# A change to a kernel

A Trainium2 kernel in raw Bass. Each change is traced through the code before it is run; then its result is given, and at the end why.

## The inputs

From the reference program:

~~~python
D_MODEL = 1024
BATCH = 1
SEQ = 256
DEPTH = 2
N_EVEN = (DEPTH + 1) // 2
N_ODD = DEPTH // 2
D_PLE = 256
D_FF = 2816
EPS = 1e-6
N_NORMS = 5
NEG_BIG = -1e30
F_MIN = 1e-6
LB_MAX = 0.999
A_HEADS = 8
A_HEAD_DIM = 64
A_WIDTH = A_HEADS * A_HEAD_DIM
A_CHUNK = 128
B_HEADS = 4
B_KEY_DIM = 128
B_VAL_DIM = 128
B_KW = B_HEADS * B_KEY_DIM
B_VW = B_HEADS * B_VAL_DIM
B_CHUNK = 64
EVEN_IN = 2 * A_WIDTH + 2 * B_KW + 2 * B_VW
EVEN_OUT = A_WIDTH + B_VW
C_HEADS = 8
C_NOPE = 128
C_ROPE = 64
C_V = 128
C_QK = C_NOPE + C_ROPE
Q_LORA = 384
KV_LORA = 256
ODD_IN = Q_LORA + KV_LORA + C_ROPE
ATTN_BLOCK = 128
ROPE_THETA = 10000.0
ATTN_SCALE = C_QK ** -0.5
DEPTH_2 = 1
ATTN_HEADS = 6
ATTN_HEAD_DIM = 64
ATTN_WIDTH = ATTN_HEADS * ATTN_HEAD_DIM
MOBA_BLOCK = 256
MOBA_TOPK = 3
MOBA_QUERY_CHUNK = 64
SSD_HEADS = 6
SSD_HEAD_DIM = 64
SSD_WIDTH = SSD_HEADS * SSD_HEAD_DIM
SSD_GROUPS = 2
SSD_STATE = 128
SSD_CONV = 4
SSD_CHUNK = 128
XBC_WIDTH = SSD_WIDTH + 2 * SSD_GROUPS * SSD_STATE
def setup_inputs(seed=0):
    out = dict(first_inputs(seed))
    for name, value in second_inputs(seed + 1).items():
        if name != "x":
            out[name + "_2"] = value
    return out
def setup_inputs(seed=0):
    import zlib
    import numpy as np
    out = dict(_drawn_inputs(seed))
    spreads = {}
    factors = {'gmlp_v_norm': 8.0,
     'gmlp_b_s': 8.0,
     'hgrn_out_norm': 8.0,
     'mla_q_a_norm': 8.0,
     'mla_kv_a_norm': 8.0,
     'mla_q_norm': 8.0,
     'mla_k_norm': 8.0,
     'conv_b_2': 7.12,
     'd_skip_2': 23.657,
     'ssd_norm_2': 15.111,
     'norm_ffn_2': 2.918,
     'norm_mix_2': 3.086,
     'dt_bias_2': 2.812,
     'a_log_2': 3.428,
     'pool_scale_2': 8.0}
    for name, (base, spread) in spreads.items():
        noise = np.random.default_rng([zlib.crc32(name.encode()), seed]).standard_normal(out[name].shape)
        drawn = base * np.exp(spread * noise) if base else spread * noise
        out[name] = __import__('jax').numpy.asarray(drawn.astype(out[name].dtype))
    for name, factor in factors.items():
        out[name] = (out[name] * factor).astype(out[name].dtype)
    return out
~~~

## The kernel

This version passes the check below. Parts that the changes do not touch are left out, as marked.

~~~python
import math
from contextlib import ExitStack
import concourse.bass as bass
from concourse import mybir
class Steps:
    def __init__(self, sem, names, calls=1):
        self.sem, self.names, self.calls, self.said = sem, names, calls, 0
    def after(self, name, call=0):
        return call * len(self.names) + self.names.index(name) + 1
    def done(self, instruction, name, call=0):
        self.said += 1
        assert self.said == self.after(name, call), (name, self.names[(self.said - 1) % len(self.names)])
        instruction.then_inc(self.sem, 1)
def build_block(nc, io, out):
    f32, f32r, i32 = mybir.dt.float32, mybir.dt.float32r, mybir.dt.int32
    ALU, ACT, AX = mybir.AluOpType, mybir.ActivationFunctionType, mybir.AxisListType
    P = 128
    T, D = io["x"].shape[1:]
    TT = T // P
    KT = D // P
# ... lines 21 to 28 left out
    PLAN = ["ffn", "even", "ffn", "ple", "ffn", "mla", "ffn", "ple", "hybrid", "ffn"]
# ... lines 30 to 48 left out
    with ExitStack() as stack:
# ... lines 50 to 58 left out
        hth = sb("hth", [P, KT, T], f32r)
        htl = sb("htl", [P, KT, T], f32r)
# ... lines 61 to 94 left out
        def bank(b, w=512):
            return ps[:, b, 0:w]
# ... lines 97 to 102 left out
        weights_used = sem("weights_used")
# ... lines 104 to 110 left out
        x_ready = sem("x_ready")
        half_ready = sem("half_ready")
# ... lines 113 to 159 left out
        def split_high(act, n):
            if n < 2:
                act.wait_ge(first_loaded[n], 32)
                nc.scalar.activation(first_part(wh, n, 0), first_part(raw, n, 0), ACT.Copy).then_inc(first_high, 1)
                act.wait_ge(raw_loaded[n], 32)
                nc.scalar.activation(first_part(wh, n, 1), first_part(raw, n, 1), ACT.Copy).then_inc(high_ready, 1)
# ... lines 166 to 194 left out
        def product(o, xh, xl, a, b, first, last):
            nc.tensor.matmul(o, xh, b, start=first, stop=False)
            nc.tensor.matmul(o, xh, a, start=False, stop=False)
            return nc.tensor.matmul(o, xl, a, start=False, stop=last)
        def by_rows(outs, k, n, kk, w, first, last, off=0, cols_n=None):
            c = cols_n or w
            a, b = wh[:, n % RING, kk * w + off:kk * w + off + c], wl[:, n % RING, kk * w + off:kk * w + off + c]
            for tt in range(TT):
                m = product(outs[tt], hth[:, k, tt * P:(tt + 1) * P], htl[:, k, tt * P:(tt + 1) * P], a, b, first, last)
            return m
        def by_columns(o, k, n, kk, w, off, first, last):
            c = kk * w + off
            a, b = wh[:, n % RING, c:c + P], wl[:, n % RING, c:c + P]
            nc.tensor.matmul(o, b, hth[:, k, :], start=first, stop=False)
            nc.tensor.matmul(o, a, hth[:, k, :], start=False, stop=False)
            return nc.tensor.matmul(o, a, htl[:, k, :], start=False, stop=last)
        def project_out(pe, s, c, n, by_halves=True, rest=None, order=(0, 1, 2, 3)):
            for j in range(4):
# ... lines 213 to 217 left out
                for i, (kk, half, tt) in enumerate(pieces):
                    k, at = 2 * order[j] + kk, kk * D + half * 512
                    m = product(bank(4 + 2 * tt + half), hth[:, k, tt * P:(tt + 1) * P], htl[:, k, tt * P:(tt + 1) * P],
                                wh[:, (n + j) % RING, at:at + 512], wl[:, (n + j) % RING, at:at + 512], j + kk == 0, j + kk == 4)
                    if j == 3 and i == 3:
                        m.then_inc(half_ready if by_halves else tile_ready, 1)
# ... lines 224 to 264 left out
        def turn_x(pe, s, b, to):
            if s == 0:
                pe.wait_ge(x_loaded, 16 * TT)
            else:
                pe.wait_ge(x_ready, 4 * (s - 1) + (3 + b // 2 if PLAN[s - 1] == "ple" else 2 * (b // 2 + 1)))
            turn_bank(b, KT, x, to)
        def turn_act(act, s, c, n_k, gain=None, banks=(0, 1, 2, 3), dst=None, part=None, order=(0, 1, 2, 3)):
            dst = hth if dst is None else dst
            for i in range(*(part or (0, (n_k + 1) // 2))):
                b = order[i]
                act.wait_ge(turned, bank_base[s][c] + i + 1)
                for k in range(2 * b, min(2 * b + 2, n_k)):
                    o = (k % 2) * T
                    g = 1.0 if gain is None else cols[:, gain + k:gain + k + 1]
                    m = nc.scalar.activation(dst[:, k, :], ps[:, banks[b], o:o + T], ACT.Copy, scale=g)
                m.then_inc(cols_high, 1)
        def turn_dve(dve, s, c, n_k, gain=None, banks=(0, 1, 2, 3), dst=None, dst_h=None, part=None, order=(0, 1, 2, 3)):
            dst = htl if dst is None else dst
            dst_h = hth if dst_h is None else dst_h
            for i in range(*(part or (0, (n_k + 1) // 2))):
                b = order[i]
                dve.wait_ge(cols_high, bank_base[s][c] + i + 1)
                for k in range(2 * b, min(2 * b + 2, n_k)):
                    o = (k % 2) * T
                    g = 1.0 if gain is None else cols[:, gain + k:gain + k + 1]
                    m = nc.vector.scalar_tensor_tensor(out=dst[:, k, :], in0=ps[:, banks[b], o:o + T], scalar=g,
                                                       in1=dst_h[:, k, :].bitcast(f32), op0=ALU.mult, op1=ALU.subtract)
                m.then_inc(cols_low, 1)
        def turn_tile(pe, s, tt, u):
            pe.wait_ge(x_ready, 4 * (s - 1) + 2 * tt + u + 1)
# ... lines 295 to 297 left out
        def tile_act(act, s, tt, u, gain):
            act.wait_ge(turned, bank_base[s][0] + 2 * tt + u + 1)
            for k in range(4 * u, 4 * u + 4):
                m = nc.scalar.activation(hth[:, k, tt * P:(tt + 1) * P], ps[:, 4 + 2 * tt + u, (k % 4) * P:(k % 4 + 1) * P], ACT.Copy,
                                         scale=cols[:, gain + k:gain + k + 1])
            m.then_inc(cols_high, 1)
        def tile_dve(dve, s, tt, u, gain):
            dve.wait_ge(cols_high, bank_base[s][0] + 2 * tt + u + 1)
            for k in range(4 * u, 4 * u + 4):
                m = nc.vector.scalar_tensor_tensor(out=htl[:, k, tt * P:(tt + 1) * P], in0=ps[:, 4 + 2 * tt + u, (k % 4) * P:(k % 4 + 1) * P],
                                                   scalar=cols[:, gain + k:gain + k + 1], in1=hth[:, k, tt * P:(tt + 1) * P].bitcast(f32),
# ... lines 309 to 312 left out
        def norm_act(act, s, gain, banks=(0, 1, 2, 3)):
            if s == 0:
                turn_act(act, s, 0, KT, gain, banks, part=(0, 1))
                act_ahead.through(act, 0)
                turn_act(act, s, 0, KT, gain, banks, part=(1, 3))
                act_ahead.through(act, 1)
                turn_act(act, s, 0, KT, gain, banks, part=(3, 4))
            elif gain is not None:
                turn_act(act, s, 0, KT, gain, banks, part=(0, 2))
                act_ahead.through(act, base[s] + 1)
                turn_act(act, s, 0, KT, gain, banks, part=(2, 4))
            if s == 0:
                act.wait_ge(x_loaded, 16 * TT)
            else:
                act.wait_ge(x_ready, 4 * s)
# ... lines 328 to 330 left out
        def norm_tiles_act(act, s, gain):
            for u in range(2):
                tile_act(act, s, 1, u, gain)
            nc.scalar.activation(xn[:, 1, :], x[:, 1, :], ACT.Square, scale=1 / math.sqrt(D),
                                 accum_out=mean_sq[:, 1:2]).then_inc(sq_ready, 1)
        def norm_pool(pool, s):
            for tt in range(TT):
                pool.wait_ge(sq_ready, TT * s + tt + 1)
# ... lines 339 to 344 stand in the diff
                dve_ahead.through(dve, 0)
                turn_dve(dve, s, 0, KT, gain, banks, part=(1, 3))
# ... lines 347 to 353 stand in the diff
            eng.wait_ge(rstd_ready, TT * (s + 1))
        def rms_diagonals(dve, s, r):
            rms(dve, s)
# ... lines 357 to 368 left out
        def add_result(dve, s, scale):
            following = base[s] + SLOTS_OF[PLAN[s]]
            dve_ahead.through(dve, following)
            for half in range(2):
                if half == 0:
                    dve.wait_ge(half_ready, len([p for p in PLAN[:s] if p != "ple"]) + 1)
                else:
                    dve.wait_ge(weights_used, base[s] + SLOTS_OF[PLAN[s]])
                for tt in range(TT):
# ... lines 378 to 383 stand in the diff
            d = w_down.rearrange("(k p) n -> p k n", p=P)
            def gate_up(slot, half, c0):
                v = raw_view(slot, 4, 2 * HC)
# ... lines 387 to 391 left out
            for j in range(2):
                if n == 0:
                    for i, (part, loaded) in enumerate(((slice(0, 2), first_loaded[j]), (slice(2, 4), raw_loaded[j]))):
                        for dst, src in gate_up(j, j, 0):
                            sp.dma_start(dst[:, part, :], src[:, part, :]).then_inc(loaded, 16)
# ... lines 397 to 409 left out
        def ffn_pe(pe, n, s, f):
            def gate_up(place, k, b=0):
                m = by_rows([bank(b), bank(b + 1)], k, place, k % 4, 2 * HC, k == 0, k == KT - 1)
                if k % 4 == 3:
                    m.then_inc(weights_used, 1)
            def down(place, first, last, halfway=None):
# ... lines 416 to 419 left out
                for i, (kk, tt, half) in enumerate(pieces):
                    at = kk * D + half * 512
                    m = product(bank(4 + 2 * tt + half), h[:, tt, kk * P:(kk + 1) * P], l[:, tt, kk * P:(kk + 1) * P],
# ... lines 423 to 426 left out
                    elif last and i == 3:
                        m.then_inc(half_ready, 1)
# ... lines 429 to 431 left out
            def turn_product(b=2):
                for tt in range(TT):
                    for kk in range(2):
                        at = tt * HC + kk * P
# ... lines 436 to 443 stand in the diff
                for b in range(4):
                    if s == 0 and b % 2 == 0:
                        for _ in range(8 if b == 0 else 0):
# ... lines 447 to 453 left out
                    if b == 0 and s > 0:
                        turn_x(pe, s, 2, FFN_BANKS[2])
                        turn_x(pe, s, 3, FFN_BANKS[3])
            def first_by_tiles(pe):
                turn_tile(pe, s, 0, 0)
                turn_tile(pe, s, 0, 1)
                for tt in range(TT):
                    for u in range(2):
# ... lines 462 to 464 left out
                        for kk in range(4):
                            k, at = 4 * u + kk, kk * 2 * HC
                            m = product(bank(tt), hth[:, k, tt * P:(tt + 1) * P], htl[:, k, tt * P:(tt + 1) * P],
                                        wh[:, r, at:at + 2 * HC], wl[:, r, at:at + 2 * HC], k == 0, k == KT - 1)
# ... lines 469 to 516 left out
        def ffn_act(act, n, s, f):
# ... lines 518 to 528 left out
            def high(c):
                act.wait_ge(blocks_moved, c * 16 + f * (NCH - 2) * 16)
                nc.scalar.activation(prod_tiles(prod_h), moved_tiles, ACT.Copy).then_inc(prod_high, 1)
            def high_turned(i, b, to):
                act.wait_ge(prod_turned, 2 * f + i)
                nc.scalar.activation(to[:, :, :], bank(b).rearrange("p (t k) -> p t k", t=TT), ACT.Copy)\
                  .then_inc(prod_high, 1)
            def split(c, j):
# ... lines 537 to 539 left out
                nc.scalar.activation(wh[:, r, :], raw[:, r, :], ACT.Copy).then_inc(high_ready, 1)
            if after_ple(s):
                norm_tiles_act(act, s, FFN_GAIN[f])
            else:
                norm_act(act, s, FFN_GAIN[f], FFN_BANKS)
# ... lines 545 to 571 left out
            if s + 1 in ple_of:
                turn_act(act, s + 1, 0, 2, dst=p_high, banks=(3,))
            act_ahead.before(act, n + FFN_SLOTS - 1)
        def ffn_dve(dve, n, s, f):
# ... lines 576 to 585 left out
            def low(c):
                dve.wait_ge(prod_high, c + (f * NCH + 1))
                nc.vector.tensor_tensor(prod_tiles(prod_l), moved_tiles, prod_tiles(prod_h).bitcast(f32),
                                        ALU.subtract).then_inc(prod_low, 1)
# ... lines 590 to 598 left out
            if after_ple(s):
                for u in range(2):
                    tile_dve(dve, s, 1, u, FFN_GAIN[f])
# ... lines 602 to 629 left out
        FFN_BANKS = (2, 3, 4, 6)
# ... lines 631 to 633 left out
        FFN_GAIN = [GAINS, GAINS + 2 * KT, GAINS + 5 * KT, GAINS + 7 * KT, FFN2]
        fs = {s: PLAN[:s].count("ffn") for s in range(len(PLAN))}
# ... lines 636 to 705 left out
        def ple_act(act, s, l):
# ... lines 707 to 719 left out
            def squares(tt):
                act.wait_ge(ple_vector.sem, ple_vector.after(f"product{tt}", l))
# ... lines 722 to 742 left out
        def ple_dve(dve, s, l):
# ... lines 744 to 750 left out
            def gain(tt):
                dve.wait_ge(ple_vector.sem, ple_vector.after(f"product{tt}", l))
                ple_vector.done(nc.vector.tensor_tensor(gained[:, tt, :], xn[:, tt, :], gain_row[:, :], ALU.mult), f"gained{tt}", l)
            def add(tt):
                dve.wait_ge(ple_rstd.sem, ple_rstd.after(f"rstd{tt}", l))
                dve.wait_ge(ple_vector.sem, ple_vector.after(f"gained{tt}", l))
                for half in range(2):
                    o = slice(half * 512, (half + 1) * 512)
                    nc.vector.scalar_tensor_tensor(out=x[:, tt, o], in0=gained[:, tt, o], scalar=ple_rs[:, tt:tt + 1],
                                                   in1=x[:, tt, o], op0=ALU.mult, op1=ALU.add).then_inc(x_ready, 1)
# ... lines 761 to 842 left out
        def even_pe(pe, s):
# ... lines 844 to 855 left out
            for b in range(4):
                turn_x(pe, s, b, b)
# ... lines 858 to 903 left out
            def under_g(k):
# ... lines 905 to 913 left out
                if k == 5:
# ... lines 915 to 917 left out
                    turn_bank(0, KT, xn, TURN_BANKS[0])
                    turn_bank(1, KT, xn, TURN_BANKS[1])
# ... lines 920 to 938 left out
            def out_piece(k, tt, half):
                r, at = (n + 12 + k // 2) % RING, (k % 2) * D + half * 512
                return product(bank(4 + 2 * tt + half), hth[:, k, tt * P:(tt + 1) * P], htl[:, k, tt * P:(tt + 1) * P],
                               wh[:, r, at:at + 512], wl[:, r, at:at + 512], k == 0, k == KT - 1)
# ... lines 943 to 946 left out
            out_piece(0, 0, 0)
            turned_by(pe, s, 1, 2)
            out_piece(0, 0, 1)
            output(1)
            pe.wait_ge(EV_ACT.sem, EV_ACT.after("g"))
            for tt, k in ((1, 0), (0, 1), (1, 1)):
                for half in range(2):
                    m = out_piece(k, tt, half)
            m.then_inc(weights_used, 1)
            for j in range(1, 4):
                take_slot(pe, n + 12 + j)
                turned_by(pe, s, 1, j + 1)
                pieces = [(kk, half, tt) for kk in range(2) for half in range(2) for tt in range(TT)]
# ... lines 960 to 965 stand in the diff
                        turn_bank(2, KT, xn, TURN_BANKS[2])
                        turn_bank(3, KT, xn, TURN_BANKS[3])
                    if j == 3 and i == 3:
                        m.then_inc(half_ready, 1)
                m.then_inc(weights_used, 1)
        def even_act(act, s):
            n = base[s]
            act.wait_ge(x_ready, 4 * (s - 1))
            act.dma_start(e_w, io["gmlp_w_s"][0].rearrange("h t s -> t h s")).then_inc(w_loaded, 16)
            norm_act(act, s, GAINS + KT)
# ... lines 976 to 996 left out
            EV_ACT.done(scaled_rows(e_v, 4, ACT.Copy), "v")
# ... lines 998 to 1001 left out
            EV_ACT.done(nc.scalar.activation(e_wt, ps[:, 2:4, :], ACT.Copy), "w_cols")
            act_ahead.through(act, n + 10)
            act.wait_ge(EV_PE.sem, EV_PE.after("keys_turned"))
            EV_ACT.done(nc.scalar.activation(e_keys, ps[:, 1:3, :], ACT.Copy), "keys")
# ... lines 1006 to 1009 left out
            turn_act(act, s, 1, KT, part=(0, 2), banks=TURN_BANKS)
# ... lines 1011 to 1013 left out
            for tt in range(TT):
                act.wait_ge(EV_PE.sem, EV_PE.after(f"o{tt}"))
                EV_ACT.done(nc.scalar.activation(e_o[:, tt, :], bank(2 + tt), ACT.Copy), f"o_copied{tt}")
# ... lines 1017 to 1020 left out
            turn_act(act, s, 1, KT, part=(2, 4), banks=TURN_BANKS)
# ... lines 1022 to 1042 left out
        def even_dve(dve, s):
            n = base[s]
            norm_dve(dve, s, GAINS + KT)
# ... lines 1046 to 1159 left out
        MH, NOPE, ROPE, QL, KVL = 8, 128, 64, 384, 256
# ... lines 1161 to 1167 left out
        m_krot = ar(TT * MH * ROPE, "p (t h d) -> p t h d", t=TT, h=MH)
        m_v = ar(TT * MH * NOPE, "p (t h d) -> p t h d", t=TT, h=MH)
        m_qt = ar(MH * T, "p (h t) -> p h t", h=MH)
        m_kt = ar(MH * T, "p (h t) -> p h t", h=MH)
        m_qrt = ar(MH // 2 * T, "p (h t) -> p h t", h=MH // 2)
        m_krt = ar(MH // 2 * T, "p (h t) -> p h t", h=MH // 2)
# ... lines 1174 to 1180 left out
        m_ss = ar(2 * TT * MH, "p (a t h) -> p a t h", a=2, t=TT)
        m_rs = ar(2 * TT * MH, "p (a t h) -> p a t h", a=2, t=TT)
# ... lines 1183 to 1191 left out
        m_ksq = xn[:, :, :].rearrange("p t (h d) -> p t h d", h=MH)
        ML_PE = Steps(sem("mla_pe"), ["k_turned0", "k_rope_turned0", "q_turned0", "scores0", "scores1", "q_turned1", "k_turned1",
# ... lines 1194 to 1196 left out
                      + [v for h in range(3, MH) for v in [f"turned{h}", f"rows_turned{h - 1}"] + [f"scores{h + 2}"] * (h + 2 < MH)
                         + [f"output{h}"]] + [f"rows_turned{MH - 1}"])
        ML_ACT = Steps(sem("mla_act"), ["sin", "c0", "c_sq_q", "c1", "c_sq_kv", "q0", "q_sq0", "k0", "k_sq0", "v0", "v1", "q1", "k_sq1",
                                        "q_sq1", "k_cols0", "q_cols0", "q2", "q_sq2", "q_cols1", "probs0", "q3", "probs1", "columns0",
                                        "k_cols1", "q_cols2", "q_cols3", "columns1", "row_high0", "probs2", "q_sq3"]
                       + [v for h in range(2, MH) for v in [f"columns{h}", f"row_high{h - 1}"] + [f"probs{h + 1}"] * (h + 1 < MH)]
                       + [f"row_high{MH - 1}"])
        ML_DVE = Steps(sem("mla_dve"), ["angles", "k_rotated", "q_rope0", "q_squares0", "k_squares0", "k_scaled0", "k_rope0", "k1",
# ... lines 1205 to 1208 left out
                       + [v for h in range(3, MH) for v in [f"row_low{h - 1}"] + [f"max{h + 2}"] * (h + 2 < MH) + [f"rows{h}"]]
                       + [f"row_low{MH - 1}"])
# ... lines 1211 to 1230 left out
        def mla_pe(pe, s):
# ... lines 1232 to 1236 left out
            for b in range(4):
                turn_x(pe, s, b, b)
            rows_product(pe, n, [bank(4), bank(5)], first_of=s)
            take_slot(pe, n + 2)
            for k in range(KT):
                m = by_rows([bank(6, 192), bank(7, 192)], k, n + 2, k, 192, k == 0, k == KT - 1)
# ... lines 1243 to 1270 left out
            def turn_k(g, banks, rope_bank):
                after_dve(f"k_scaled{g}")
                for h in range(4 * g, 4 * g + 4):
                    for tt in range(TT):
                        at = (h % 2) * T + tt * P
                        m = nc.tensor.transpose(ps[:, banks[h % 4 // 2], at:at + P], m_k[:, tt, h, :], ident[:, :])
# ... lines 1277 to 1322 left out
                m = nc.tensor.matmul(ps[:, 1, P:2 * P], m_probs_t[:, 2 * P:3 * P], m_v[:, 1, h, :], start=False, stop=True)
                ML_PE.done(m, f"output{h}")
            def turn_rows(h):
                after_dve(f"rows{h}")
# ... lines 1327 to 1345 stand in the diff
            after_act("q1")
            q_product(2, n + 7)
            after_act("q_cols0")
            after_dve("q_rope_cols0")
# ... lines 1350 to 1368 left out
            for h in range(2, MH):
# ... lines 1370 to 1373 left out
                else:
                    turn_rows(h - 1)
                    if h + 2 < MH:
                        scores(h + 2)
                out_product(h - 2, 0)
# ... lines 1379 to 1387 stand in the diff
                act.wait_ge(ML_PE.sem, ML_PE.after(name))
            norm_act(act, s, GAINS + (5 + 1) * KT)
            rms(act, s)
# ... lines 1391 to 1394 left out
            ML_ACT.done(scaled_rows(m_c[:, :, 0:512], 4, ACT.Copy), "c0")
            turn_act(act, s, 1, 5, QA, banks=(0, 1, 6), part=(0, 2))
# ... lines 1397 to 1405 left out
            scaled_rows(m_c[:, :, 512:640], 6, ACT.Copy, 128)
            for tt in range(TT):
                m = nc.scalar.activation(m_kr[:, tt, :], ps[:, 6 + tt, 128:192], ACT.Copy, scale=rstd[:, tt:tt + 1])
# ... lines 1409 to 1412 left out
            turn_act(act, s, 1, 5, QA, banks=(0, 1, 6), part=(2, 3))
            def q_rows(c):
                act.wait_ge(weights_used, n + 4 if c == 0 else n + 6 + c)
                for tt in range(TT):
                    m = nc.scalar.activation(m_q[:, tt, 2 * c:2 * c + 2, :], ps[:, Q_BANKS[c] + tt, 0:384].rearrange("p (h d) -> p h d", h=2),
                                             ACT.Copy, scale=m_crs[:, tt:tt + 1])
# ... lines 1419 to 1433 left out
            for tt in range(TT):
                m = nc.scalar.activation(m_k[:, tt, 0:4, :], kv(0)[:, tt, :, 0:NOPE], ACT.Copy, scale=m_crs[:, TT + tt:TT + tt + 1])
# ... lines 1436 to 1438 left out
            for tt in range(TT):
                m = nc.scalar.activation(m_v[:, tt, 0:4, :], kv(0)[:, tt, :, NOPE:2 * NOPE], ACT.Copy, scale=m_crs[:, TT + tt:TT + tt + 1])
# ... lines 1441 to 1443 left out
            for dst, part in ((m_k, slice(0, NOPE)), (m_v, slice(NOPE, 2 * NOPE))):
                m = nc.scalar.activation(dst[:, 0, 4:8, :], kv(4)[:, 0, :, part], ACT.Copy, scale=m_crs[:, TT:TT + 1])
# ... lines 1446 to 1452 left out
            def k_cols(g, b0, b1):
                after_pe(f"k_turned{g}")
                for j, b in enumerate((b0, b1)):
                    m = nc.scalar.activation(m_kt[:, 4 * g + 2 * j:4 * g + 2 * j + 2, :].rearrange("p h t -> p (h t)"), bank(b), ACT.Copy,
                                             scale=cols[:, KN:KN + 1])
                ML_ACT.done(m, f"k_cols{g}")
            def q_cols(c, b):
                after_pe(f"q_turned{min(c, 2)}")
                ML_ACT.done(nc.scalar.activation(m_qt[:, 2 * c:2 * c + 2, :].rearrange("p h t -> p (h t)"), bank(b), ACT.Copy,
# ... lines 1462 to 1468 left out
            def columns(h):
# ... lines 1470 to 1472 left out
                ML_ACT.done(nc.scalar.activation(m_probs_t, bank(0, 3 * P), ACT.Copy), f"columns{h}")
            def row_high(h):
                after_pe(f"rows_turned{h}")
                ML_ACT.done(nc.scalar.activation(hth[:, h, :], ps[:, 1, T:2 * T], ACT.Copy), f"row_high{h}")
# ... lines 1477 to 1494 left out
            for h in range(2, MH):
                columns(h)
                row_high(h - 1)
                if h + 1 < MH:
# ... lines 1499 to 1502 left out
            row_high(MH - 1)
# ... lines 1504 to 1526 left out
        def mla_dve(dve, s):
# ... lines 1528 to 1532 left out
            norm_dve(dve, s, GAINS + (5 + 1) * KT)
# ... lines 1534 to 1543 left out
            rest, part = 2 * math.pi, 6.28125
            for _ in range(3):
                dve_link(dve, nc.vector.scalar_tensor_tensor(out=m_ang, in0=m_n, scalar=-part, in1=m_ang, op0=ALU.mult, op1=ALU.add))
                rest -= part
                part = math.ldexp(round(math.ldexp(rest, 20)), -20) if _ == 0 else rest
# ... lines 1549 to 1664 left out
            for h in range(3, MH):
                row_low(h - 1)
                if h + 2 < MH:
# ... lines 1668 to 1672 left out
            row_low(MH - 1)
# ... lines 1674 to 1719 left out
        HA_ACT = Steps(sem("hyb_attn_act"), ["probs0", "columns0", "probs1", "columns1", "probs2", "columns2", "row_high0", "probs3",
                                             "columns3", "probs4", "columns4", "row_high1", "probs5", "columns5", "ssd_high",
                                             "rest_high"])
        HA_DVE = Steps(sem("hyb_attn_dve"), ["max0", "max1", "max2", "rows0", "max3", "rows1", "y_squares", "max4", "row_low0", "rows2",
                                             "max5", "rows3", "row_low1", "rows4", "y_rows", "rows5", "ssd_low", "rest_low"])
# ... lines 1725 to 1735 left out
        def hybrid_pe(pe, s):
            n = base[s]
            for b in range(4):
                turn_x(pe, s, b, b)
# ... lines 1740 to 1792 left out
            def turn_qk(ks, banks, name):
                for i, k in enumerate(ks):
                    for tt in range(TT):
                        at = (i % 2) * T + tt * P
                        m = nc.tensor.transpose(ps[:, banks[i // 2], at:at + P], h_u[:, tt, k * P:(k + 1) * P], ident[:, :])
# ... lines 1798 to 1820 left out
            turn_qk((4, 5), (2,), "k_turned")
            pe.wait_ge(HY_DVE.sem, HY_DVE.after("pool_low"))
            for g in range(SG):
                c = slice(g * SR * SD, (g + 1) * SR * SD)
# ... lines 1825 to 1833 stand in the diff
            def attn_scores(h):
                for qt in range(TT):
                    c0, w = qt * P, (qt + 1) * P
                    m = nc.tensor.matmul(ps[:, h % 2, c0:c0 + w], hyb_q(h, 0)[:, qt * P:(qt + 1) * P], hyb_q(h, 1)[:, 0:w],
                                         start=True, stop=True)
                HA_PE.done(m, f"scores{h}")
            def attn_turn(h):
                pe.wait_ge(HA_ACT.sem, HA_ACT.after(f"probs{h}"))
# ... lines 1842 to 1844 left out
            def attn_output(h):
                pe.wait_ge(HA_ACT.sem, HA_ACT.after(f"columns{h}"))
                if h in (2, 4):
                    pe.wait_ge(HA_DVE.sem, HA_DVE.after(f"row_low{h // 2 - 1}"))
                elif h > 0:
                    pe.wait_ge(HA_DVE.sem, HA_DVE.after(f"rows{h - 1}"))
# ... lines 1851 to 1857 left out
            def attn_rows(j):
                pe.wait_ge(HA_DVE.sem, HA_DVE.after(f"rows{2 * j + 1}"))
# ... lines 1860 to 1864 left out
            out_piece(6, 0)
# ... lines 1866 to 1869 left out
            out_piece(6, 1)
            attn_turn(0)
            attn_scores(2)
            out_piece(7, 0)
# ... lines 1874 to 1880 left out
            out_piece(7, 1).then_inc(weights_used, 1)
# ... lines 1882 to 1885 left out
            out_piece(0, 0)
# ... lines 1887 to 1889 left out
            out_piece(0, 1)
            attn_output(4)
            attn_turn(5)
            out_piece(1, 0)
            attn_output(5)
            pe.wait_ge(HA_DVE.sem, HA_DVE.after("y_rows"))
            HA_PE.done(turn_rows((4, 5), 0), "ssd_turned")
            out_piece(1, 1).then_inc(weights_used, 1)
            pe.wait_ge(HA_DVE.sem, HA_DVE.after("rows5"))
            HA_PE.done(turn_rows((2, 3), 1), "rest_turned")
            pe.wait_ge(HA_DVE.sem, HA_DVE.after("ssd_low"))
            take_slot(pe, n + 14)
            for k in (4, 5):
                for half in range(2):
                    m = out_piece(k, half)
# ... lines 1905 to 1916 stand in the diff
            HY_ACT.done(nc.scalar.activation(h_ea, a_log[:, :], ACT.Exp), "ea")
            rms(act, s)
            act_ahead.before(act, n + 5)
            act.wait_ge(weights_used, n + 6)
            for tt in range(TT):
                m = nc.scalar.activation(h_prow[:, tt, :], ps[:, 4 + tt, SH:SH + HC], ACT.Copy, scale=rstd[:, tt:tt + 1])
# ... lines 1923 to 1930 left out
            HY_ACT.done(scaled_rows(h_u[:, :, 1024:1536], 0, ACT.Copy), "u2")
# ... lines 1932 to 1934 left out
            nc.scalar.activation(h_xs, ps[:, 2:4, 0:3 * P], ACT.Copy)
            HY_ACT.done(nc.scalar.activation(h_b, ps[:, 2:4, 3 * P:4 * P], ACT.Copy), "xs_rows")
# ... lines 1937 to 1940 left out
            HY_ACT.done(scaled_rows(h_u[:, :, 0:512], 4, ACT.Copy), "u0")
# ... lines 1942 to 1947 left out
            HY_ACT.done(nc.scalar.activation(h_qkt[:, 0:4, :], ps[:, 0:2, :], ACT.Copy), "qk_cols")
            act.wait_ge(weights_used, n + 12)
            HY_ACT.done(scaled_rows(h_u[:, :, 512:1024], 6, ACT.Copy), "u1")
            act.wait_ge(HY_PE.sem, HY_PE.after("pool_turned"))
            HY_ACT.done(nc.scalar.activation(hth[:, 6:8, :].rearrange("p k t -> p (k t)"), bank(3), ACT.Copy), "pool_high")
            act.wait_ge(HY_PE.sem, HY_PE.after("k_turned"))
            HY_ACT.done(nc.scalar.activation(h_qkt[:, 4:6, :].rearrange("p k t -> p (k t)"), bank(2), ACT.Copy), "k_cols")
            act_ahead.through(act, n + 14)
            def probs(h):
                act.wait_ge(HA_DVE.sem, HA_DVE.after(f"max{h}"))
# ... lines 1958 to 1960 left out
                HA_ACT.done(m, f"probs{h}")
            def columns(h):
                act.wait_ge(HA_PE.sem, HA_PE.after(f"turned{h}"))
                HA_ACT.done(nc.scalar.activation(h_probs_t[h % 2], bank(2, 3 * P), ACT.Copy), f"columns{h}")
            def row_high(j):
                act.wait_ge(HA_PE.sem, HA_PE.after(f"rows_turned{j}"))
                HA_ACT.done(nc.scalar.activation(hth[:, j, :], ps[:, 3, T:2 * T], ACT.Copy), f"row_high{j}")
            probs(0)
            for h in range(GH):
                columns(h)
                if h in (2, 4):
                    row_high(h // 2 - 1)
                if h + 1 < GH:
                    probs(h + 1)
                if h == 3:
                    act_ahead.through(act, n + 15)
            act.wait_ge(HA_PE.sem, HA_PE.after("ssd_turned"))
            HA_ACT.done(nc.scalar.activation(hth[:, 4:6, :].rearrange("p k t -> p (k t)"), bank(0), ACT.Copy), "ssd_high")
            act.wait_ge(HA_PE.sem, HA_PE.after("rest_turned"))
            HA_ACT.done(nc.scalar.activation(hth[:, 2:4, :].rearrange("p k t -> p (k t)"), bank(1), ACT.Copy), "rest_high")
            act_ahead.before(act, n + 15)
        def hybrid_pool(pool, s):
            pool_link(pool, nc.gpsimd.memset(h_pw, 0.0))
            for b in range(2):
                pool.dma_start(h_pw[64 * b:64 * b + 64, :, 64 * b:64 * b + 64],
                               io["pool_w_2"][0].rearrange("(a b) c d -> b c a d", b=2)[b]).then_inc(pw_loaded, 16)
# ... lines 1987 to 2004 left out
            pool.wait_ge(HA_DVE.sem, HA_DVE.after("y_squares"))
            pool_link(pool, nc.gpsimd.tensor_scalar(h_yss, h_yss, 1.0 / (SR * SD), EPS, ALU.mult, ALU.add))
            HY_POOL.done(nc.gpsimd.tensor_tensor(h_yrs, h_yss, minus_half[:, 0:4], ALU.pow), "y_rstd")
        def hybrid_dve(dve, s):
# ... lines 2009 to 2107 left out
            def low(k, n_k, src):
                return nc.vector.tensor_tensor(htl[:, k:k + n_k, :].rearrange("p k t -> p (k t)"), src,
                                               hth[:, k:k + n_k, :].bitcast(f32).rearrange("p k t -> p (k t)"), ALU.subtract)
            dve.wait_ge(HY_ACT.sem, HY_ACT.after("pool_high"))
            HY_DVE.done(low(6, 2, bank(3)), "pool_low")
# ... lines 2113 to 2119 left out
            def maxima(h):
# ... lines 2121 to 2129 left out
                HA_DVE.done(nc.vector.tensor_reduce(sm[:, 1:2], pr[:, P:3 * P], AX.X, ALU.max, negate=True), f"max{h}")
            def rows(h):
# ... lines 2132 to 2137 left out
                HA_DVE.done(m, f"rows{h}")
            def row_low(j):
                dve.wait_ge(HA_ACT.sem, HA_ACT.after(f"row_high{j}"))
                HA_DVE.done(low(j, 1, ps[:, 3, T:2 * T]), f"row_low{j}")
# ... lines 2142 to 2152 left out
            HA_DVE.done(nc.vector.tensor_reduce(h_yss, h_ysq.rearrange("p t n -> p (t n)").rearrange("p (n d) -> p n d", d=SR * SD),
# ... lines 2154 to 2164 left out
            HA_DVE.done(nc.vector.tensor_tensor(xn[:, :, 384:768].rearrange("p t (g d) -> p t g d", g=SG),
                                                h_y.rearrange("p t (g d) -> p t g d", g=SG),
                                                repeated(h_yrs.rearrange("p (t g) -> p t g", t=TT), 3, SR * SD), ALU.mult), "y_rows")
            rows(5)
            dve_ahead.through(dve, n + 15)
            dve.wait_ge(HA_ACT.sem, HA_ACT.after("ssd_high"))
            HA_DVE.done(low(4, 2, bank(0)), "ssd_low")
            dve.wait_ge(HA_ACT.sem, HA_ACT.after("rest_high"))
            HA_DVE.done(low(2, 2, bank(1)), "rest_low")
            add_result(dve, s, 1.0)
        def skip(y, xs):
            for tt in range(TT):
                m = nc.vector.tensor_tensor(y[:, tt * SH:(tt + 1) * SH, :], xs[:, tt * SH:(tt + 1) * SH, :],
                                            repeated(d_skip[:, :], 2, SD), ALU.mult)
            return m
# ... lines 2180 to 2203 left out
        def final_dve(dve):
# ... lines 2205 to 2216 left out
            dve.wait_ge(gain_loaded, 16 * (PLAN.count("ple") + 1))
# ... lines 2218 to 2237 left out
        def _(sp):
            for tt in range(TT):
                sp.dma_start(x[:, tt, :], io["x"][0, tt * P:(tt + 1) * P, :]).then_inc(x_loaded, 16)
            for s, name in enumerate(PLAN):
                n, f = base[s], fs[s]
# ... lines 2243 to 2248 left out
                if name == "ple":
                    ple_load(sp, s, ples[s])
                if name == "ffn":
# ... lines 2252 to 2262 left out
        def _(pool):
# ... lines 2264 to 2271 left out
            for s, name in enumerate(PLAN):
# ... lines 2273 to 2281 left out
                if name == "ple":
# ... lines 2283 to 2285 left out
        def _(act):
            load_rows(act, PARAM_ROWS)
            act.wait_ge(cols_turned, 1)
            nc.scalar.activation(cols[:, :], ps[:, 3, 0:ROWS_A], ACT.Copy).then_inc(cols_ready, 1)
            nc.scalar.activation(conv_cols[:, :], ps[:, 3, P:P + ROWS_B], ACT.Copy).then_inc(cols_ready, 1)
# ... lines 2291 to 2293 left out
            for s, name in enumerate(PLAN):
# ... lines 2295 to 2298 left out
                if name == "hybrid":
                    hybrid_act(act, s)
                if name == "ple":
                    ple_act(act, s, ples[s])
                if name == "ffn":
                    if s == len(PLAN) - 1:
                        act.wait_ge(x_ready, 4 * s)
                        act.dma_start(gain_row[:, :], io["norm_final_2"].rearrange("(o n) -> o n", o=1).partition_broadcast(P))\
                           .then_inc(gain_loaded, 16)
                    ffn_act(act, base[s], s, fs[s])
            final_act(act)
        @block.vector
        def _(dve):
            dve.wait_ge(cols_ready, 2)
# ... lines 2313 to 2320 left out
            for s, name in enumerate(PLAN):
# ... lines 2322 to 2329 left out
                if name == "ple":
                    ple_dve(dve, s, ples[s])
                if name == "ffn":
                    ffn_dve(dve, base[s], s, fs[s])
            final_dve(dve)
        @block.tensor
        def _(pe):
# ... lines 2337 to 2343 left out
            for s, name in enumerate(PLAN):
# ... lines 2345 to 2350 left out
                if name == "ple":
                    ple_pe(pe, s, ples[s])
                if name == "ffn":
                    ffn_pe(pe, base[s], s, fs[s])
# ... lines 2355 to 2373 left out
~~~

## The check

Each version is built for the chip and then run in the instruction-level simulator with its race detector on. The run must end, and the outputs must be finite and agree with the reference within bounds. A version can fail by a data race, a semaphore race, a deadlock, NaN or inf, wrong values, a read of memory that it has not written, or a refusal by the build. The simulator fills memory that was never written with NaN and refuses most reads of bytes that still belong to an earlier tile.

## Change 1, to the kernel above

~~~diff
--- before.py
+++ after.py
@@ -339,6 +339,12 @@
                 pool_link(pool, nc.gpsimd.tensor_scalar(mean_sq[:, tt:tt + 1], mean_sq[:, tt:tt + 1], EPS, None, ALU.add))
                 nc.gpsimd.tensor_tensor(rstd[:, tt:tt + 1], mean_sq[:, tt:tt + 1], minus_half[:, 0:1], ALU.pow)\
                   .then_inc(rstd_ready, 1)
+        def turned_ahead(s):
+            return 0 < s < len(PLAN) and PLAN[s] == "ffn" and PLAN[s - 1] != "ple"
+        def turn_ahead(pe, s):
+            if turned_ahead(s):
+                for b in range(2):
+                    turn_x(pe, s, b, FFN_BANKS[b])
         def norm_dve(dve, s, gain, banks=(0, 1, 2, 3)):
             if s == 0:
                 turn_dve(dve, s, 0, KT, gain, banks, part=(0, 1))
@@ -347,7 +353,8 @@
                 dve_ahead.through(dve, 1)
                 turn_dve(dve, s, 0, KT, gain, banks, part=(3, 4))
             else:
-                turn_dve(dve, s, 0, KT, gain, banks, part=(0, 2))
+                if not turned_ahead(s):
+                    turn_dve(dve, s, 0, KT, gain, banks, part=(0, 2))
                 dve_ahead.through(dve, base[s] + 1)
                 turn_dve(dve, s, 0, KT, gain, banks, part=(2, 4))
         def rms(eng, s):
@@ -378,6 +385,8 @@
                     a = x[:, tt, half * 512:(half + 1) * 512]
                     nc.vector.scalar_tensor_tensor(out=a, in0=bank(4 + 2 * tt + half), scalar=scale, in1=a,
                                                    op0=ALU.mult, op1=ALU.add).then_inc(x_ready, 1)
+                if half == 0 and turned_ahead(s + 1):
+                    turn_dve(dve, s + 1, 0, KT, FFN_GAIN[fs[s + 1]], FFN_BANKS, part=(0, 2))
         def ffn_load(sp, n, w_gate, w_up, w_down):
             g = w_gate.rearrange("(k p) n -> p k n", p=P)
             u = w_up.rearrange("(k p) n -> p k n", p=P)
@@ -436,8 +445,9 @@
                         m = nc.tensor.transpose(ps[:, b, at:at + P], prod[:, tt, kk * P:(kk + 1) * P], ident[:, :])
                 m.then_inc(prod_turned, 1)
             def first_by_features(pe):
-                turn_x(pe, s, 0, FFN_BANKS[0])
-                turn_x(pe, s, 1, FFN_BANKS[1])
+                if not turned_ahead(s):
+                    turn_x(pe, s, 0, FFN_BANKS[0])
+                    turn_x(pe, s, 1, FFN_BANKS[1])
                 if s == 0:
                     turn_x(pe, s, 2, FFN_BANKS[2])
                     turn_x(pe, s, 3, FFN_BANKS[3])
@@ -960,6 +970,8 @@
                 if j == 3:
                     pieces.sort(key=lambda v: v[1])
                 for i, (kk, half, tt) in enumerate(pieces):
+                    if j == 3 and i == 7:
+                        turn_ahead(pe, s + 1)
                     m = out_piece(2 * j + kk, tt, half)
                     if j == 1 and i == 3:
                         pe.wait_ge(rows_ready, TT * (call_base[s][1] + 1))
@@ -1327,19 +1339,19 @@
                 for tt in range(TT):
                     m = nc.tensor.transpose(ps[:, 1, T + tt * P:T + (tt + 1) * P], xn[:, tt, h * P:(h + 1) * P], ident[:, :])
                 ML_PE.done(m, f"rows_turned{h}")
-            def out_product(h, half):
+            def out_product(h, half, tts=range(TT)):
                 place = n + 9 + h // 2
                 if half == 0:
                     after_dve(f"row_low{h}")
                     if h % 2 == 0:
                         take_slot(pe, place)
                 at = (h % 2) * D + half * 512
-                for tt in range(TT):
+                for tt in tts:
                     m = product(bank(4 + 2 * tt + half), hth[:, h, tt * P:(tt + 1) * P], htl[:, h, tt * P:(tt + 1) * P],
                                 wh[:, place % RING, at:at + 512], wl[:, place % RING, at:at + 512], h == 0, h == MH - 1)
                 if h == MH - 1 and half == 0:
                     m.then_inc(half_ready, 1)
-                if h % 2 == 1 and half == 1:
+                if h % 2 == 1 and half == 1 and tts[-1] == TT - 1:
                     m.then_inc(weights_used, 1)
             turn_k(0, (2, 3), 4)
             turn_q(0, (5,), 6)
@@ -1379,9 +1391,13 @@
                 output(h)
                 out_product(h - 2, 1)
             turn_rows(MH - 1)
-            for h in (MH - 2, MH - 1):
-                out_product(h, 0)
-                out_product(h, 1)
+            out_product(MH - 2, 0)
+            out_product(MH - 2, 1, (0,))
+            out_product(MH - 1, 0)
+            out_product(MH - 2, 1, (1,))
+            out_product(MH - 1, 1, (0,))
+            turn_ahead(pe, s + 1)
+            out_product(MH - 1, 1, (1,))
         def mla_act(act, s):
             n = base[s]
             def after_pe(name):
@@ -1825,9 +1841,9 @@
                 m = nc.tensor.matmul(ps[:, 3, c], h_c[:, 5 + g, P:T], h_state[:, c], start=True, stop=True)
             HY_PE.done(m, "y")
             OUT_PLACE = {k: n + 12 + OUT_ORDER.index(k // 2) for k in range(KT)}
-            def out_piece(k, half):
+            def out_piece(k, half, tts=range(TT)):
                 at, r = (k % 2) * D + half * 512, OUT_PLACE[k] % RING
-                for tt in range(TT):
+                for tt in tts:
                     m = product(bank(4 + 2 * tt + half), hth[:, k, tt * P:(tt + 1) * P], htl[:, k, tt * P:(tt + 1) * P],
                                 wh[:, r, at:at + 512], wl[:, r, at:at + 512], k == 6, k == 3)
                 return m
@@ -1905,12 +1921,12 @@
             m.then_inc(weights_used, 1)
             pe.wait_ge(HA_DVE.sem, HA_DVE.after("rest_low"))
             take_slot(pe, n + 15)
-            for half in range(2):
-                for k in (2, 3):
-                    m = out_piece(k, half)
-                if half == 0:
-                    m.then_inc(half_ready, 1)
-            m.then_inc(weights_used, 1)
+            out_piece(2, 0)
+            out_piece(3, 0).then_inc(half_ready, 1)
+            out_piece(2, 1)
+            out_piece(3, 1, (0,))
+            turn_ahead(pe, s + 1)
+            out_piece(3, 1, (1,)).then_inc(weights_used, 1)
         def hybrid_act(act, s):
             n = base[s]
             norm_act(act, s, MIX2)
~~~

### Trace

1. The hunks, in the diff's order.
- New `turned_ahead(s)` and `turn_ahead(pe, s)`: transposes of `x` into `FFN_BANKS[0]`, `FFN_BANKS[1]` (PSUM banks 2 and 3), semaphore `turned`.
- `norm_dve`: part (0, 2) is skipped when turned ahead (`htl` 0 to 3, `cols_low`).
- `add_result`: after half 0, `turn_dve` part (0, 2) for s+1 (banks 2 and 3, `hth`, `htl`, `cols_high`, `cols_low`).
- `first_by_features`: the first two `turn_x` calls are skipped when turned ahead.
- `even_pe`: `turn_ahead` before piece 7 of j = 3.
- `out_product` in `mla_pe`: a `tts` argument and a changed `weights_used` condition.
- Tail of `mla_pe`: the last pieces are reordered, with `turn_ahead` before the last.
- `out_piece` in `hybrid_pe`: a `tts` argument.
- Tail of `hybrid_pe`: `turn_ahead` before `out_piece(3, 1, (1,))`.

2. Which steps are affected. PLAN is 0 ffn, 1 even, 2 ffn, 3 ple, 4 ffn, 5 mla, 6 ffn, 7 ple, 8 hybrid, 9 ffn. `turned_ahead` holds for 2, 6 and 9. Step 4 follows ple, and 0 and 10 are excluded by `0 < s < len(PLAN)`. The three callers are steps 1, 5 and 8, one for each. Asked about 10, `turned_ahead` would give False. `FFN_GAIN`, `FFN_BANKS` and `fs` are assigned in `build_block`, and the helpers look them up only when the engine bodies call them.

3. Can `turn_ahead` hang PE? `turn_x(pe, s+1, b, ...)` waits for `x_ready` at 4s + 2*(b//2+1) = 4s + 2 for b = 0 and 1. Those are the two half 0 adds of step s. They wait only for `half_ready`. In even it is incremented at `j == 3 and i == 3`, before i = 7. In mla it is incremented in `out_product(MH - 1, 0)`, and in hybrid on `out_piece(3, 0)`, both earlier in PE's stream. No cycle arises there.

4. Can the new `turn_dve` in `add_result` hang DVE? It waits for `cols_high` from ACT. ACT reaches that in `norm_act` of s+1, whose first printed statement for s > 0 with a gain is `turn_act(act, s, 0, KT, gain, banks, part=(0, 2))`, and this waits for `turned`. PE gives `turned` in `turn_ahead` without needing ACT. DVE then waits for `weights_used`, which PE gives after its last piece; PE needs nothing further from DVE for that. ACT's `x_ready` 4*s wait comes after its first turns. The loop is open on the printed lines. Slot handling inside `act_ahead` is left out, but PE's last piece waits on neither ACT nor DVE after `x_ready`, so `weights_used` still arrives.

5. Counts. In mla, `out_product(6, 1, (0,))` and `(1,)` have h even, so they give no increment. `out_product(7, 1, (0,))` has `tts[-1]` = 0 and gives none; `(1,)` gives one. `range(TT)[-1]` is 1, so the earlier calls are unchanged. `take_slot` and `row_low` waits sit in the half 0 calls, one for h = 6 and one for h = 7, before the half 1 calls of each. In hybrid, one `half_ready` and one `weights_used` remain. `turned`, `cols_high` and `cols_low` keep their totals, since each removed call has its moved twin.

6. Accumulation. The mla tail writes bank 5 with h = 6 then 7 and bank 7 with h = 6 then 7; `h == 0` and `h == MH - 1` still mark first and last. Hybrid gives k = 2 then k = 3 for each tile. The transposes go to banks 2 and 3 and the remaining sums stand in 5 and 7. The Trainium skill's PSUM page limits a `first_mm` clear to its own bank, so the open group in bank 7 is untouched. DVE reads banks 4 and 6 during half 0 while PE writes 5 and 7. No bank is shared there.

7. Are banks 2 and 3 free? In hybrid the `columns` copies read bank 2 and `row_high`/`row_low` read the upper half of bank 3, and PE has by then waited for `rest_low`, late in DVE's list after `row_low1` and `rows5`. The final turned rows lie in banks 0 and 1. In mla the bank numbers of the scores are in left-out lines, so nothing is rested on them; bank 1 holds the last turned rows. In even, `o_copied` reads banks 2 and 3, and those copies precede the `turn_act` part (2, 4) that j = 3 waits on.

8. Now `hth` itself. Once `turned` arrives, ACT runs `turn_act` for s+1, part (0, 2): b = 0 writes `hth[:, 0, :]` and `hth[:, 1, :]`, b = 1 writes `hth[:, 2, :]` and `hth[:, 3, :]`. DVE follows with the same planes of `htl`. Does the piece held back behind `turn_ahead` read any of planes 0 to 3?

9. Even: at j = 3 the pieces are sorted by half, so i = 7 is kk = 1, half 1, tt = 1, with k = 2*3 + 1 = 7. It reads plane 7. Planes 0 to 3 were read by earlier matmuls, and the skill's TensorE page says MATMULs complete in program order, so `turned` covers those reads. Closed.

10. Mla: the held piece is `out_product(MH - 1, 1, (1,))`, h = 7, plane 7. Planes 4 to 7 are overwritten only after part (2, 4), whose transposes wait for `x_ready` 4s + 4, hence for `weights_used`. Closed.

11. Hybrid: the output order differs. `k == 6` is first and `k == 3` is last. The held piece is `out_piece(3, 1, (1,))`. Its three matmuls read `hth[:, 3, P:2P]` twice and `htl[:, 3, P:2P]` once. The b = 1 transposes increment `turned` before these three are issued. ACT then writes `hth[:, 3, :]`, all 256 columns, after `act.wait_ge(turned, bank_base[9][0] + 2)`. DVE next writes `htl[:, 3, :]` after `cols_high`.

12. Is there any other order between them? The held matmuls' sole increment is `weights_used`. ACT's printed path is `act_ahead.before(act, n + 15)`, placed before `norm_act`, with slot n+15 already asked for at h == 3 by `act_ahead.through(act, n + 15)`. In `norm_act` the turn precedes `act_ahead.through(act, base[s] + 1)` and the `x_ready` 4*s wait. DVE's `turn_dve` stands in the half 0 branch, ahead of its `weights_used` wait for half 1. The opening lines of `ffn_act` are left out, but DVE's printed path has no such wait. Before the change the turns stood after every output piece on PE, so `turned` ordered these reads; the move removed that ordering. The planes overlap on partitions 0 to 127, columns 128 to 255 of plane 3.

13. Weighing. The counts, PSUM groups and waits close, and no cycle appears. One fault stands: in step 8 the last hybrid output matmuls read plane 3 of `hth` and `htl` with nothing ordering them against the ACT and DVE writes for step 9. The missing order is certain on every schedule, even where the timing lets PE read first, and a race detector looks at order. Wrong values would be only the possible consequence. The forecast is a data race on `hth` or `htl` at the end of the hybrid layer.

Verdict before the run: it fails with a data race (chance of passing: 5 in 100).

### Result

The version deadlocked.

~~~text
DeadlockException: Deadlock detected!
simulate(): machine quiescent with 59 timeline(s) still parked — deadlock:
  core 0 I-1809: parked on SemWait { wait: SyncWait { sync_type: semaphore, id: 117, ant_name: Some("x_ready"), wait_mode: sem_ge_imm, wait_value: Some(36), wait_reg: None }, receive_overhead_ns: 4 }
  core 0 I-3133: parked on SemWait { wait: SyncWait { sync_type: semaphore, id: 124, ant_name: Some("cols_high"), wait_mode: sem_ge_imm, wait_value: Some(46), wait_reg: None }, receive_overhead_ns: 7 }
  core 0 I-7070: parked on SemWait { wait: SyncWait { sync_type: semaphore, id: 125, ant_name: Some("cols_low"), wait_mode: sem_ge_imm, wait_value: Some(46), wait_reg: None }, receive_overhead_ns: 29 }
[cut]
~~~

## Trying a fix

The first parked wait asks `x_ready` for 36 = 4*9. ACT has such a wait outside `norm_act`, before the `gain_row` load of step 9, ahead of `ffn_act`. DVE's new `turn_dve` in `add_result` of step 8 waits for `cols_high`, likely the 46, and the likely PE wait for `cols_low` 46 follows. Only the half 0 adds have run, so `x_ready` stands at 34. The half 1 adds stand behind `turn_dve`, which needs ACT's first turn, which stands behind the 36. The gain load must wait for a count already given: 34 still follows the ple reads and every half 0 add. Steps 2 and 6 have no such load. Step 11's unordered plane 3 access is hidden behind this hang; the patch puts the b = 1 turn after the held hybrid piece.

~~~diff
--- before.py
+++ after.py
@@ -342,7 +342,7 @@
         def turned_ahead(s):
             return 0 < s < len(PLAN) and PLAN[s] == "ffn" and PLAN[s - 1] != "ple"
-        def turn_ahead(pe, s):
+        def turn_ahead(pe, s, banks=range(2)):
             if turned_ahead(s):
-                for b in range(2):
+                for b in banks:
                     turn_x(pe, s, b, FFN_BANKS[b])
         def norm_dve(dve, s, gain, banks=(0, 1, 2, 3)):
@@ -1926,6 +1926,7 @@
             out_piece(2, 1)
             out_piece(3, 1, (0,))
-            turn_ahead(pe, s + 1)
+            turn_ahead(pe, s + 1, (0,))
             out_piece(3, 1, (1,)).then_inc(weights_used, 1)
+            turn_ahead(pe, s + 1, (1,))
         def hybrid_act(act, s):
             n = base[s]
@@ -2319,5 +2320,5 @@
                 if name == "ffn":
                     if s == len(PLAN) - 1:
-                        act.wait_ge(x_ready, 4 * s)
+                        act.wait_ge(x_ready, 4 * s - 2)
                         act.dma_start(gain_row[:, :], io["norm_final_2"].rearrange("(o n) -> o n", o=1).partition_broadcast(P))\
                            .then_inc(gain_loaded, 16)
~~~

ACT's wait for 34 is met by the half 0 adds, so it reaches its turns, DVE gets `cols_high` and the half 1 adds follow. The b = 0 turn frees only planes 0 and 1; the b = 1 increment of `turned` now follows the reads of plane 3. All semaphore totals stay. The remaining risk is a use of `gain_row` or of banks 2 and 3 in left-out lines, or a race that the hang hid. A pass is likely. Chance of passing: 86 in 100.

The patched version passed the check.

The run confirms that the hang is gone; it was not run on a chip. The patch cures the fault and gives up one overlap: hybrid's b = 1 turns follow its last piece. No run tested the `gain_row` hunk or the split alone.

The cause's "unordered plane 3 access is hidden" is false: the wait for 36 ordered it, and 34 would open it. "The gain load must wait" is too strong: loading after `ffn_act` also breaks the cycle.

## Why change 1 failed

The rule comes from the code and the message: a wait must not need an increment that stands behind it through another queue. In the passing kernel the wait before the `gain_row` load was harmless, because no turn stood between the two halves of `add_result`.

A second rule bears on the patch: before a plane of `hth` or `htl` is rewritten, something must order the write after the last matmul that reads it. Until the gain wait was lowered, it gave that order at step 9, since `weights_used` and the half 1 adds follow the held piece. With 34 the patched version lets the `turned` count give it: the transposes of b = 1, which release planes 2 and 3, stand after `out_piece(3, 1, (1,))`. No run showed that race.

A chip would hang too: the Trainium skill's page on debugging hangs names unsatisfiable semaphore waits as a cause.

The trace in hindsight. Step 4 went wrong. It took `norm_act`'s `turn_act` as the first thing ACT does for s+1 and so found no cycle. The printed ACT body has a wait before `ffn_act` in the case `if s == len(PLAN) - 1:`, and putting s = 9 there shows the hang. The remark that `weights_used` still arrives is beside the point, as DVE never reaches that wait.

Step 12 is also wrong for this version. The same wait orders ACT's write of `hth[:, 3, :]` after the held piece, and DVE's `htl` write follows ACT. The overlap in step 11 would become an unordered access once the wait is lowered to 34. The patched version avoids it by turning b = 1 after the held piece. Step 13 inherits both errors.

Step 3 is loose where it says that the half 0 adds wait only for `half_ready`: `dve_ahead.through(dve, following)` stands before them in `add_result`. That call is not the cause here, since the patched version keeps it.

To carry over. When work for the next step is moved between two increments of one semaphore, list every wait that the partner engine issues before its share of that work, those in the engine's top-level loop and special cases of the last step included, and compare each value with the count reached at that point.
